# A change to a kernel

A Trainium2 kernel in raw Bass. Each change is traced through the code before it is run; then its result is given, and at the end why.

## The inputs

From the reference program:

~~~python
D_MODEL = 2048
BATCH = 1
SEQ = 256
DEPTH = 1
GDN_HEAD_DIM = 128
GDN_HEADS = D_MODEL // GDN_HEAD_DIM
GDN_WIDTH = GDN_HEADS * GDN_HEAD_DIM
CONV_K = 4
CHUNK = 64
SWA_HEAD_DIM = 64
SWA_Q_HEADS = D_MODEL // SWA_HEAD_DIM
SWA_KV_HEADS = SWA_Q_HEADS // 8
SWA_Q_WIDTH = SWA_Q_HEADS * SWA_HEAD_DIM
SWA_KV_WIDTH = SWA_KV_HEADS * SWA_HEAD_DIM
WINDOW = 128
N_BRANCH = 2
D_FF = 4 * D_MODEL
PROJ_SIZES = (3 * GDN_WIDTH, GDN_WIDTH, GDN_HEADS, GDN_HEADS, SWA_Q_WIDTH, SWA_KV_WIDTH, SWA_KV_WIDTH, N_BRANCH * D_MODEL)
D_IN = 3 * GDN_WIDTH + GDN_WIDTH + 2 * GDN_HEADS + SWA_Q_WIDTH + 2 * SWA_KV_WIDTH + N_BRANCH * D_MODEL
NORM_EPS = 1e-6
kernel_name = "hybrid_gdn_swa_gated_parallel_trunk"
_drawn_inputs = setup_inputs
def setup_inputs(seed: int = 0) -> dict:
    key = jax.random.key(seed)
    ks = jax.random.split(key, 16)
    f32 = jnp.float32
    nrm = lambda k, shape, scale: jax.random.normal(k, shape, f32) * scale
    dt = jnp.exp(jax.random.uniform(ks[5], (DEPTH, GDN_HEADS), f32, np.log(1e-3), np.log(1e-1)))
    return {
        "x": jax.random.normal(ks[0], (BATCH, SEQ, D_MODEL), f32),
        "norm1_g": 1.0 + nrm(ks[1], (DEPTH, D_MODEL), 0.02),
        "w_in": nrm(ks[2], (DEPTH, D_MODEL, D_IN), D_MODEL ** -0.5),
        "conv_w": nrm(ks[3], (DEPTH, CONV_K, 3 * GDN_WIDTH), CONV_K ** -0.5),
        "a_log": jnp.log(jax.random.uniform(ks[4], (DEPTH, GDN_HEADS), f32, 1.0, 16.0)),
        "dt_bias": dt + jnp.log(-jnp.expm1(-dt)),
        "gdn_norm_g": 1.0 + nrm(ks[6], (DEPTH, GDN_HEAD_DIM), 0.02),
        "attn_sinks": nrm(ks[7], (DEPTH, SWA_Q_HEADS), 0.5),
        "w_branch_gdn": nrm(ks[8], (DEPTH, GDN_WIDTH, D_MODEL), GDN_WIDTH ** -0.5),
        "w_branch_swa": nrm(ks[9], (DEPTH, SWA_Q_WIDTH, D_MODEL), SWA_Q_WIDTH ** -0.5),
        "w_out": nrm(ks[10], (DEPTH, D_MODEL, D_MODEL), D_MODEL ** -0.5),
        "norm2_g": 1.0 + nrm(ks[11], (DEPTH, D_MODEL), 0.02),
        "w_ff_up": nrm(ks[12], (DEPTH, D_MODEL, D_FF), D_MODEL ** -0.5),
        "w_ff_down": nrm(ks[13], (DEPTH, D_FF, D_MODEL), D_FF ** -0.5),
        "final_norm_g": 1.0 + nrm(ks[14], (D_MODEL,), 0.02),
    }
def setup_inputs(seed=0):
    import zlib
    import numpy as np
    out = dict(_drawn_inputs(seed))
    spreads = {}
    factors = {'norm1_g': 4.347,
     'gdn_norm_g': 8.0,
     'attn_sinks': 142.203,
     'norm2_g': 12.745,
     'final_norm_g': 21.416}
    for name, (base, spread) in spreads.items():
        noise = np.random.default_rng([zlib.crc32(name.encode()), seed]).standard_normal(out[name].shape)
        drawn = base * np.exp(spread * noise) if base else spread * noise
        out[name] = jnp.asarray(drawn.astype(out[name].dtype))
    for name, factor in factors.items():
        out[name] = (out[name] * factor).astype(out[name].dtype)
    return out
~~~

## The kernel

This version passes the check below. Parts that the changes do not touch are left out, as marked.

~~~python
from contextlib import ExitStack
import concourse.bass as bass
from concourse import mybir
import numpy as np
ALU = mybir.AluOpType
ACT = mybir.ActivationFunctionType
F32 = mybir.dt.float32
F32R = mybir.dt.float32r
AX_X = mybir.AxisListType.X
P = 128
T = 256
NT = T // P
D = 2048
KT = D // P
DFF = 4 * D
NB = 512
HG = 4
NG = 4
C = 64
NCH = T // C
U = NT * HG
HQ = 8
CK = 2
CPO = KT // CK
# ... lines 25 to 28 left out
LEVELS = 5
# ... lines 30 to 34 left out
FF_UP, FF_DOWN = 8, 4
CH_FF = OUT_FF * CPO
CH_HALF = FF_UP * CPO + FF_DOWN * 2 * CPO
N_CHUNKS = CH_FF + 2 * CH_HALF
G, BETA, BHALF, K_OUT, Q_OUT, K_DEC, DCOL, CHDEC0, CHDEC1 = range(9)
M_AT, M_X, M_U, M_V, M_B0, M_B1, M_KQ = range(7)
# ... lines 41 to 56 left out
DVE_TAPS = {ITEM_K: (-3, 0, 0), ITEM_Q: (8, 8, 16), ITEM_V: (31, 31, 31)}
DVE_SILU = {ITEM_K: 5, ITEM_Q: 16, ITEM_V: 33}
DVE_ROWS, DVE_NK, DVE_KQ, DVE_KK, DVE_EYE, DVE_KQM, DVE_NQ, DVE_VB, DVE_Z = 4, 7, 11, 14, 17, 19, 22, 35, 38
DVE_INV = (21, 21, 24, 31, 34)
DVE_RH, DVE_O, DVE_S = (37, 41, 49, 52), (38, 45, 49, 56), (38, 47, 52, None)
# ... lines 62 to 68 stand in the diff
            return where.enter_context(nc.sbuf_tensor(name, shape, dt))
        def sem(name):
            return ctx.enter_context(nc.semaphore(name))
        masks = sb("masks_sb", [P, 5 * P + 12 * C])
        colp = sb("colp_sb", [P, 48 * 4 + 2 * KT + 3])
# ... lines 74 to 88 left out
        with ExitStack() as mixers:
            og_hi = sb("og_hi", [P, KT, T], F32R, mixers)
            og_lo = sb("og_lo", [P, KT, T], F32R, mixers)
            with ExitStack() as gdn:
                rawg = sb("rawg", [P, 4, NT, NB], where=gdn)
                cT = sb("cT", [P, HG, T], where=gdn)
# ... lines 95 to 98 left out
                zs = sb("zs", [P, HG, T], where=gdn)
                mats = sb("mats", [P, 7, U, C], where=gdn)
                solve = sb("solve", [P, U, 2, C], where=gdn)
# ... lines 102 to 106 left out
            with ExitStack() as swa:
                os_hi = sb("os_hi", [P, KT, T], F32R, swa)
                os_lo = sb("os_lo", [P, KT, T], F32R, swa)
                gb = sb("gb", [P, NT, NB], where=swa)
                qfix = sb("qfix", [P, NT, NB], where=swa)
                qTs = sb("qTs", [P, 4, T], where=swa)
                kfix = sb("kfix", [P, T], where=swa)
                vfix = sb("vfix", [P, NT, C], where=swa)
                dist = sb("dist_sb", [P, 3 * P], where=swa)
# ... lines 116 to 122 stand in the diff
                lsum = sb("lsum", [P, HQ, 2], where=swa)
                esink = sb("esink", [P, HQ, 2], where=swa)
        with ExitStack() as mlp:
            act_hi = sb("act_hi", [P, 32, T], F32R, mlp)
            act_lo = sb("act_lo", [P, 32, T], F32R, mlp)
            rbuf = sb("rbuf", [P, 2, NT, NB], where=mlp)
            nat = sb("nat", [P, NT, D], where=mlp)
            fgain = sb("fgain_sb", [P, D], where=mlp)
        acc = ctx.enter_context(nc.psum_tensor("acc", [P, 2, NT, NB], F32))
        J = ctx.enter_context(nc.psum_tensor("J", [P, 4, NB], F32))
# ... lines 133 to 143 left out
        Q_SCALE, GATE_SCALE = 3, 4
        RH = mats[:, M_B0].rearrange("p u c -> p (u c)")
        VO = mats[:, M_V].rearrange("p u c -> p (u c)")
        qnT, vbT = (a[:].rearrange("p t n -> p (t n)").rearrange("p (h t) -> p h t", h=HG) for a in (qn, vb))
        zs2 = zs[:].rearrange("p h t -> p (h t)")
# ... lines 149 to 152 left out
        def halves():
            return [(slice(ck * C, ck * C + C), slice((1 - ck) * C, (2 - ck) * C)) for ck in range(2)]
        qn3, kn3, vb3 = (a[:].rearrange("p t (h e) -> p (t h) e", h=HG) for a in (qn, kn, vb))
        cT2 = cT[:].rearrange("p h t -> p (h t)")
        cTu = cT[:].rearrange("p h (t e) -> p (h t) e", t=NT)
        nat1 = rawg[:].rearrange("p a t n -> p (a t n)").rearrange("p (t d) -> p t d", t=NT)
        w_ba_sb = zs[:].rearrange("p h t -> p (h t)")[:, 0:512]
        ba = vb[:].rearrange("p t n -> p (t n)")
        baT = kn[0:32, 0, 0:T]
# ... lines 162 to 167 stand in the diff
        def wide(a, n):
            return a.unsqueeze(2).broadcast_to([a.shape[0], a.shape[1], n])
        def over(a, n):
            return a.unsqueeze(1).broadcast_to([a.shape[0], n, a.shape[1]])
        step_begun = sem("step_begun")
        ident_in, colp_in = sem("ident_in"), sem("colp_in")
        params_in, x_in, x_back, raw_in = sem("params_in"), [sem(f"x_in{i}") for i in range(4)], [sem(f"x_back{i}") for i in range(4)], [sem(f"raw_in{i}") for i in range(RING)]
        hi_ready, lo_ready, chunk_used = sem("hi_ready"), sem("lo_ready"), sem("chunk_used")
        ssq_x, sum_link, sum_ready, half_ready, r_x = (
            sem(n) for n in ("ssq_x", "sum_link", "sum_ready", "half_ready", "r_x"))
        turn_T, turn_hi, turn_lo = sem("turn_T"), sem("turn_hi"), sem("turn_lo")
        wba_ready, ba_done, baT_ready, ba_T, ba_link, ba_act = (
            sem(n) for n in ("wba_ready", "ba_done", "baT_ready", "ba_T", "ba_link", "ba_act"))
        g_ready, decay_done, sc_ready = sem("g_ready"), sem("decay_done"), sem("sc_ready")
        rawg_a, rawg_d, cw_ready, par_ready = sem("rawg_a"), sem("rawg_d"), sem("cw_ready"), sem("par_ready")
        front_T, conv_0, conv_tap, tanh_done, silu_done, back_T = (
            sem(n) for n in ("front_T", "conv_0", "conv_tap", "tanh_done", "silu_done", "back_T"))
        vb_done, nsq_done, nssq_done, nr_link, nr_done, norm_done = (
            sem(n) for n in ("vb_done", "nsq_done", "nssq_done", "nr_link", "nr_done", "norm_done"))
        qk_T, kq_a, kq_d = sem("qk_T"), sem("kq_a"), sem("kq_d")
# ... lines 188 to 195 stand in the diff
        osq_done, ossq_done, or_done, on_done, o_T, og_hi_done, og_lo_done = (
            sem(n) for n in ("osq_done", "ossq_done", "or_done", "on_done", "o_T", "og_hi_done", "og_lo_done"))
        kv_a, kv_d, kv_T, kT_done, sq_a, sq_d = (sem(n) for n in ("kv_a", "kv_d", "kv_T", "kT_done", "sq_a", "sq_d"))
        dist_in, qfix_done, fix_done, q_T, qT_a, qT_d = (
# ... lines 200 to 207 stand in the diff
        x_added, y_dve, y_act, y_out = sem("x_added"), sem("y_dve"), sem("y_act"), sem("y_out")
        half_used, half_added, nat_ready, nat_link = (sem(n) for n in ("half_used", "half_added", "nat_ready", "nat_link"))
        block = ctx.enter_context(nc.Block())
        @block.sync
        def _(sp):
# ... lines 213 to 237 left out
        def _(pe):
            mm, tr = nc.tensor.matmul, nc.tensor.transpose
# ... lines 240 to 245 left out
            def by_halves(c0, par, aT_hi, aT_lo, nch):
                for t in range(NT):
                    for c in range(nch - RING, nch):
                        if t == 0:
                            pe.wait_ge(lo_ready, c0 + (c + 1))
# ... lines 251 to 253 left out
            def output(c0, par, aT_hi, aT_lo, free, jobs=None, nch=CPO, h0=0, before=None, end=None, fine=None):
                for c in range(nch if end is None else end):
                    if before:
                        before(c)
                    pe.wait_ge(lo_ready, c0 + (c + 1))
                    if c == 0:
                        for s_free, v in free:
                            if not isinstance(v, int) or v > 0:
                                pe.wait_ge(s_free, v)
                    for k in range(CK):
                        for t in range(NT):
                            last = product(par, t, aT_hi, aT_lo, c, k, c == 0 and k == 0, c == nch - 1 and k == CK - 1)
                            if k == CK - 1 and t == NT - 1:
                                last.then_inc(chunk_used, 1)
                            if fine:
                                fine(NT * (h0 + c * CK + k) + t)
                        if jobs:
                            jobs(h0 + c * CK + k)
            def bank(k, i, src):
# ... lines 273 to 282 left out
            def turn_group(src, b0, sem_, dst_cols=None):
                for m in range(HG):
                    for t in range(NT):
                        ins = tr(J[:, b0 + m // 2, (m % 2) * T + t * P:(m % 2) * T + (t + 1) * P],
                                 src[:, t, m * P:(m + 1) * P], ident)
                ins.then_inc(sem_, 1)
            def k_step(s, g):
                if s == PE_FRONT[ITEM_K]:
# ... lines 291 to 293 left out
                    turn_group(rawg[:, ITEM_K], BANK[ITEM_K], front_T)
                if s == PE_BACK[ITEM_K]:
                    pe.wait_ge(silu_done, 4 * g + 1)
                    for t in range(NT):
# ... lines 298 to 310 stand in the diff
                    t, hd = divmod(u, HG)
                    for ck in range(2):
                        c = 2 * t + ck
                        kc = kq[:, hd, c * P + ck * C:c * P + ck * C + C]
                        oc = kq[:, hd, c * P + (1 - ck) * C:c * P + (1 - ck) * C + C] if other else kc
                        ins = mm(J[ck * C:ck * C + C, bank, u * C:(u + 1) * C], kc, oc, start=True, stop=True)
                ins.then_inc(done, 1)
            def gdn_step(s, g):
                k_step(s, g)
                if s == PE_ROWS:
# ... lines 321 to 323 left out
                    mm(J[:, 3], chunk_ones, mat(M_B1), start=True, stop=True).then_inc(rows_done, 1)
# ... lines 325 to 339 left out
                if s == PE_KQ:
                    pe.wait_ge(silu_done, 4 * g + 2)
                    inner(3, True, kqp_done)
                if s == PE_BACK[ITEM_Q]:
                    pe.wait_ge(kqm_done, g + 1)
# ... lines 345 to 353 left out
                if s == PE_BACK[ITEM_V]:
                    pe.wait_ge(silu_done, 4 * g + 3)
                    for t in range(NT):
                        for m in range(HG):
                            ins = tr(J[:, 2 + t, m * P:(m + 1) * P], cT[:, m, t * P:(t + 1) * P], ident)
                    ins.then_inc(back_T, 1)
                for lv in range(LEVELS):
                    if s == PE_INV_V[lv]:
                        pe.wait_ge(bt_ready, LEVELS * g + (lv + 1))
                        if lv:
                            pe.wait_ge(inv_done, LEVELS * g + lv)
# ... lines 365 to 382 stand in the diff
                    if s == PE_P1[c]:
                        pe.wait_ge(s_ready, NCH * g + (c + 1))
                        pe.wait_ge(silu_done, 4 * g + 2)
                        if c:
                            pe.wait_ge(o_done, NCH * g + (NCH + c))
                        for hd in range(HG):
                            ins = mm(J[:, 0, hd * P:(hd + 1) * P], kq[:, hd, c * P:(c + 1) * P], S[:, hd],
# ... lines 390 to 410 left out
            def swa_step(h, j):
                if h == 3:
                    pe.wait_ge(qfix_done, j + 1)
                    pe.wait_ge(fix_done, j + 1)
                    turn_group(qfix, 0, q_T)
                for i in range(PAIRS):
                    if h == PV[i]:
# ... lines 418 to 433 stand in the diff
                            for b in range(3):
                                ins = tr(J[:, 2 + pb, b * P:(b + 1) * P], prob[:, pb, b * P:(b + 1) * P], ident)
                        ins.then_inc(p_T, 1)
                for i in range(PAIRS):
                    if h == SCORE[i]:
# ... lines 439 to 442 left out
                        else:
                            pe.wait_ge(bias_done, PAIRS * j + i)
                        for pb in range(2):
                            r = slice(pb * C, pb * C + C)
# ... lines 447 to 455 stand in the diff
                    pe.wait_ge(wba_ready, 2)
                    for kt in range(KT):
                        w = slice(kt * 32, (kt + 1) * 32)
                        o = J[0:32, 1, 0:T]
                        mm(o, wba_hi[:, w], hT_hi[:, kt, :], start=(kt == 0), stop=False)
                        mm(o, wba_lo[:, w], hT_hi[:, kt, :], start=False, stop=False)
# ... lines 462 to 526 left out
            def mix1(j):
                c0 = j * (2 * CPO) + OUT_MIX1 * CPO
                output(c0, 1, hT_hi, hT_lo, [(gate_done, j)], lambda h: swa_step(h, j), h0=0)
                output(c0 + CPO, 0, og_hi, og_lo, [(sq_a, 4), (sq_d, 4), (merged, j)], lambda h: swa_step(h, j), h0=16)
            mix1(0)
            with pe.Fori(1, 4) as j:
                mix1(j)
            for j in range(4):
# ... lines 535 to 541 stand in the diff
                       turn_pair(2, i - 1, x_added, i) if i else turn_last(1, merged, 8),
                       before=turned_by(1) if i == 0 else None)
            def up_out(p, c0, prev, free, before=None, first=None):
                def job(h):
                    if first is not None:
# ... lines 547 to 553 left out
            for hf in range(2):
                c0, r0, x0 = CH_FF + hf * CH_HALF, FF_UP * hf, 4 + 4 * hf
# ... lines 556 to 577 left out
        def _(act):
            A = nc.scalar.activation
            def split(q, k):
# ... lines 581 to 586 left out
                A(w_hi[:, slot], raw[:, slot], ACT.Copy).then_inc(hi_ready, 1)
            def output(q0, jobs, epilogue, nch=CPO, h0=0, turned=None):
                for c in range(nch):
                    split(q0, c + AHEAD)
                    if turned is not None and c + 2 < CPO:
                        turn(turned, c + 2)
                    for k in range(CK):
                        if jobs:
                            jobs(h0 + c * CK + k)
                epilogue()
            def turn(k, i):
                dst = og_hi if k == 1 else hT_hi
                act.wait_ge(turn_T, 8 * k + i + 1)
                if k == 1:
                    A(dst[:, 2 * i:2 * i + 2, :], J[:, i % 4].rearrange("p (a t) -> p a t", a=2), ACT.Copy,
                      scale=0.5).then_inc(turn_hi, 1)
                    return
                for kk in range(2):
                    ins = A(dst[:, 2 * i + kk, :], J[:, i % 4, kk * T:(kk + 1) * T], ACT.Copy,
                            scale=gain_cols[k][:, 2 * i + kk:2 * i + kk + 1])
# ... lines 607 to 626 left out
            def conv(n, g, dst):
                act.wait_ge(front_T, 3 * g + (n + 1))
                for m in range(HG):
                    ins = A(dst[:, m], J[:, BANK[n] + m // 2, (m % 2) * T:(m % 2 + 1) * T], ACT.Copy,
                            scale=cwg[:, n, m, 3:4])
# ... lines 632 to 638 left out
            def k_step(h, g):
# ... lines 640 to 642 left out
                if h == ACT_TANH[ITEM_K]:
                    act.wait_ge(conv_tap, 9 * g + 3)
                    A(vbT, cT[:], ACT.Tanh, scale=0.5).then_inc(tanh_done, 1)
                if h == ACT_NSQ[ITEM_K]:
                    norm_squares(ITEM_K, g, kn3, 0)
            def gdn_step(h, g):
                k_step(h, g)
                if h == ACT_EXP:
# ... lines 651 to 653 left out
                    A(mat(M_B0), J[:, 3].rearrange("p (u c) -> p u c", u=U), ACT.Copy).then_inc(exp_done, 1)
# ... lines 655 to 661 left out
                if h == ACT_KQ:
                    act.wait_ge(qk_T, g + 1)
                    dst = kq[:, :, 0:T].rearrange("p h (a c) -> p h a c", a=4)[:, :, 0:4:3]
                    A(dst, J[:, 0].rearrange("p (h a c) -> p h a c", h=HG, a=2), ACT.Copy).then_inc(kq_a, 1)
                if h == ACT_TANH[ITEM_Q]:
                    act.wait_ge(conv_tap, 9 * g + 6)
                    A(vbT, qnT, ACT.Tanh, scale=0.5).then_inc(tanh_done, 1)
                if h == ACT_NSQ[ITEM_Q]:
                    norm_squares(ITEM_Q, g, qn3, 1)
                if h == ACT_CONV[ITEM_V]:
# ... lines 672 to 692 stand in the diff
                        act.wait_ge(p2_done, NCH * g + (c + 1))
                        A(VO, J[:, 1], ACT.Copy).then_inc(vo_done, 1)
                for t in range(NT):
                    if h == ACT_OSQ[t]:
                        act.wait_ge(qt_done, g + 1)
# ... lines 698 to 709 left out
            def swa_step(h, j):
                if h == 0:
                    act.wait_ge(sq_d, 4)
                    act.wait_ge(sq_a, 4)
                    A(qfix[:], xres[:, :, bass.ds(j * NB, NB)], ACT.Copy).then_inc(qfix_done, 1)
                if h == 3:
                    act.wait_ge(q_T, j + 1)
                    A(qTs[:, 0:2], J[:, 0].rearrange("p (a t) -> p a t", a=2), ACT.Copy).then_inc(qT_a, 1)
                for i in range(PAIRS):
                    if h == EXPS[i]:
                        act.wait_ge(negm_done, PAIRS * j + (i + 1))
                        if i:
                            act.wait_ge(p_T, PAIRS * j + i)
                        for pb in range(2):
                            s = 2 * i + pb
                            A(prob[:, pb, 0:P], sbuf_s[:, pb, 0:P], ACT.Exp, bias=negm[:, s, 0:1], accum_out=lsum[:, s, 0:1])
                            A(prob[:, pb, P:3 * P], sbuf_s[:, pb, P:3 * P], ACT.Exp, bias=negm[:, s, 1:2],
                              accum_out=lsum[:, s, 1:2])
                            ins = A(esink[:, s], negm[:, s], ACT.Exp, bias=slf[:, 1, s:s + 1])
                        ins.then_inc(exps_done, 1)
# ... lines 730 to 741 stand in the diff
            for k in range(AHEAD):
                split(0, k)
                if k < 2:
                    turn(0, k)
            tb, e, l, ea = ba[:, 64:96], ba[:, 128:160], ba[:, 160:192], ba[:, 192:224]
            ba3 = ba[:, 0:64].rearrange("p (t b h) -> p t b h", t=NT, b=2)
            def decay_step(h):
# ... lines 749 to 753 left out
                if h == 17:
                    act.wait_ge(params_in, 48)
                    A(wba_hi[:], w_ba_sb, ACT.Copy).then_inc(wba_ready, 1)
                if h == 22:
# ... lines 758 to 763 left out
                    A(e, e, ACT.Exp, scale=-1.0).then_inc(ba_act, 1)
# ... lines 765 to 780 left out
            def window(q0, jobs):
                for n in range(4):
                    def ops(n=n):
# ... lines 784 to 789 left out
                        else:
                            A(rawg[:, n, 0], acc[:, n % 2, 0], ACT.Copy, scale=row_scale(0, 0)).then_inc(rawg_a, 1)
# ... lines 792 to 811 left out
            for n in range(5):
                def ops(n=n):
                    if n == 0:
                        act.wait_ge(front_T, 3 * NG - 2)
                        A(kdup[:, 0].rearrange("p (k d c) -> p k d c", k=4, d=2),
                          acc[:, 0, 0, 0:T].rearrange("p (k c) -> p k c", k=4).unsqueeze(2).broadcast_to([P, 4, 2, C]), ACT.Copy,
                          scale=row_scale(0, 0))
                        A(vs[:, 0], acc[:, 0, 0, T:2 * T], ACT.Copy, scale=row_scale(0, 0)).then_inc(kv_a, 1)
                    else:
                        A(xres[:, 0, (n - 1) * NB:n * NB], acc[:, n % 2, 0], ACT.Copy,
                          scale=row_scale(Q_SCALE, 0)).then_inc(sq_a, 1)
                q = (OUT_SWA + n) * (CPO // RING)
                output(q, kv_step, read(q + CPO // RING, ops), h0=16 * n)
            def gate(par, k):
                def ops():
                    if not isinstance(k, int) or k > 0:
                        act.wait_ge(merged, k)
# ... lines 829 to 887 left out
            for t in range(NT):
# ... lines 889 to 892 left out
                A(nat[:, t, 2 * NB:3 * NB], nat[:, t, 2 * NB:3 * NB], ACT.Copy, scale=row_scale(2, t)).then_inc(y_act, 1)
        @block.vector
        def _(dve):
            V = nc.vector
            tt, ts, stt = V.tensor_tensor, V.tensor_scalar, V.scalar_tensor_tensor
            def split(q, k):
# ... lines 899 to 902 left out
                tt(w_lo[:, slot], raw[:, slot], w_hi[:, slot].bitcast(F32), ALU.subtract).then_inc(lo_ready, 1)
            def output(q0, jobs, epilogue, nch=CPO, h0=0, turned=None):
                for c in range(nch):
                    split(q0, c + AHEAD)
                    if turned is not None and c + 2 < CPO:
                        turn(turned, c + 2)
                    for k in range(CK):
                        if jobs:
                            jobs(h0 + c * CK + k)
                epilogue()
            def turn(k, i):
                hi, lo = (og_hi, og_lo) if k == 1 else (hT_hi, hT_lo)
# ... lines 915 to 931 left out
            def k_step(h, g):
                if h == DVE_CW:
                    V.tensor_copy(cwg[:], conv_w[:, :, bass.ds(g * HG, HG), :]).then_inc(cw_ready, 1)
# ... lines 935 to 937 left out
                if h == DVE_SILU[ITEM_K]:
                    dve.wait_ge(tanh_done, 4 * g + 1)
                    stt(out=cT[:], in0=vbT, scalar=1.0, in1=cT[:], op0=ALU.add, op1=ALU.mult).then_inc(silu_done, 1)
                if h == DVE_NK:
                    dve.wait_ge(nsq_done, 2 * g + 1)
                    ts(rg[:, 0], rg[:, 0], 1.0, 4 * EPS, ALU.mult, ALU.add).then_inc(nssq_done, 1)
            def gdn_step(h, g):
                if h == DVE_PAR:
                    dve.wait_ge(sc_ready, 1)
                    dve.wait_ge(ba_act, 6)
                    V.tensor_copy(scg[:].rearrange("p k t h -> p (k t) h"),
                                  sc[:].rearrange("p k t h -> p (k t) h")[:, :, bass.ds(g * HG, HG)]).then_inc(par_ready, 1)
                k_step(h, g)
                if h == DVE_ROWS:
                    dve.wait_ge(rows_done, g + 1)
                    tt(mat(M_V), J[:, 2].rearrange("p (u c) -> p u c", u=U), wide(scu(DCOL), C), ALU.subtract).then_inc(x0_link, 1)
                    dve.wait_ge(x0_link, g + 1)
                    ts(mat(M_X), mat(M_V), 0.0, None, ALU.min)
                    ts(mat(M_U), mat(M_V), 0.0, None, ALU.max).then_inc(arg_done, 1)
# ... lines 957 to 959 left out
                    V.tensor_copy(dst, J[:, 1].rearrange("p (h a c) -> p h a c", h=HG, a=2)).then_inc(kq_d, 1)
                if h == DVE_KK:
                    dve.wait_ge(kk_done, g + 1)
                    dve.wait_ge(mask_done, 6 * g + 6)
# ... lines 964 to 974 stand in the diff
                if h == DVE_SILU[ITEM_Q]:
                    dve.wait_ge(tanh_done, 4 * g + 2)
                    dst = kq[:].rearrange("p h (t e) -> p h t e", t=NT)[:, :, :, C:C + P]
                    src, th = (a.rearrange("p h (t e) -> p h t e", t=NT) for a in (qnT, vbT))
                    stt(out=dst, in0=th, scalar=1.0, in1=src, op0=ALU.add, op1=ALU.mult).then_inc(silu_done, 1)
                if h == DVE_KQM:
                    dve.wait_ge(kqp_done, g + 1)
                    dve.wait_ge(mask_done, 6 * g + 1)
                    tt(mat(M_KQ), J[:, 3].rearrange("p (u c) -> p u c", u=U), mat(M_KQ), ALU.mult).then_inc(kqm_done, 1)
                if h == DVE_NQ:
                    dve.wait_ge(nsq_done, 2 * g + 2)
                    f = 4 * EPS * P
                    for r, to in halves():
                        ins = ts(rg[to, 3], rg[r, 1], f, 4 * EPS * f, ALU.mult, ALU.add)
                    ins.then_inc(nq_done, 1)
                for s in (1, 2, 3):
                    if h == DVE_TAPS[ITEM_V][s - 1]:
# ... lines 992 to 998 stand in the diff
                        ins = tt(vb3[:, t * HG:(t + 1) * HG], J[:, 2 + t].rearrange("p (h e) -> p h e", h=HG),
                                 wide(scu(BHALF)[:, t * HG:(t + 1) * HG], P), ALU.mult)
                    ins.then_inc(vb_done, 1)
                if h == DVE_Z:
                    dve.wait_ge(tanh_done, 4 * g + 4)
                    stt(out=zs2, in0=zs2, scalar=1.0, in1=z_raw, op0=ALU.add, op1=ALU.mult).then_inc(silu_done, 1)
                for lv in range(LEVELS):
                    if h == DVE_INV[lv]:
                        dve.wait_ge(zpass, LEVELS * g + (lv + 1))
# ... lines 1008 to 1018 stand in the diff
                    t, ck = divmod(c, 2)
                    kr, qr = slice(ck * C, ck * C + C), slice((1 - ck) * C, (2 - ck) * C)
                    if h == DVE_RH[c]:
                        dve.wait_ge(p1_done, NCH * g + (c + 1))
# ... lines 1023 to 1043 left out
                if h == DVE_OSUM:
                    dve.wait_ge(osq_done, 2 * g + 2)
                    dve.wait_ge(nq_done, g + 1)
                    stt(out=rg[:, 2], in0=rg[:, 2], scalar=4.0 / P, in1=rg[:, 3], op0=ALU.mult, op1=ALU.add).then_inc(ossq_done, 1)
                if h == DVE_OSCALE:
                    dve.wait_ge(or_done, g + 1)
                    dve.wait_ge(silu_done, 4 * g + 4)
# ... lines 1051 to 1053 left out
                if h == DVE_OT:
                    dve.wait_ge(o_T, g + 1)
                    for b in range(2):
# ... lines 1057 to 1059 left out
                        hi, lo = (o[:, heads, :].rearrange("p h (t a c) -> p (h t) a c", t=NT, a=2) for o in (og_hi, og_lo))
# ... lines 1061 to 1064 left out
            def swa_step(h, j):
                if h == 0:
# ... lines 1067 to 1070 left out
                    V.tensor_copy(slf[:], rowp[:, 64:128].rearrange("p (a n) -> p a n", a=2)[:, :, bass.ds(j * HQ, HQ)]).then_inc(fix_done, 1)
# ... lines 1072 to 1074 left out
                for i in range(PAIRS):
                    pair = slice(2 * i, 2 * i + 2)
                    if h == SCORE[i]:
                        dve.wait_ge(score_done, PAIRS * j + (i + 1))
# ... lines 1079 to 1081 left out
                        else:
                            dve.wait_ge(exps_done, PAIRS * j + i)
# ... lines 1084 to 1086 left out
                        ins.then_inc(bias_done, 1)
                        dve.wait_ge(bias_done, PAIRS * j + (i + 1))
                        V.tensor_reduce(r3[:, pair], sbuf_s[:].rearrange("p s (a k) -> p s a k", a=3), AX_X, ALU.max).then_inc(max_link, 1)
                        dve.wait_ge(max_link, j * HQ + (2 * i + 1))
                        tt(r3[:, pair, 1:2], r3[:, pair, 1:2], r3[:, pair, 2:3], ALU.max).then_inc(max_link, 1)
                        dve.wait_ge(max_link, j * HQ + (2 * i + 2))
                        for n in (2 * i, 2 * i + 1):
                            ins = ts(negm[:, n], r3[:, n, 0:2], slf[:, 1, n:n + 1], -1.0, ALU.max, ALU.mult)
# ... lines 1095 to 1115 stand in the diff
                dve.wait_ge(sum_link, k + 1)
                ts(stat[:, 0:2], stat[:, 0:2], 1.0 / D, EPS, ALU.mult, ALU.add).then_inc(sum_ready, 1)
            def turn_last(k, then=None):
                def job(h):
                    if h == 4 or h == 6:
# ... lines 1121 to 1136 left out
            def decay_step(h):
                if h == 15:
                    row_sums(0)
                if h == 17:
                    dve.wait_ge(wba_ready, 1)
                    tt(wba_lo[:], w_ba_sb, wba_hi[:].bitcast(F32), ALU.subtract).then_inc(wba_ready, 1)
# ... lines 1143 to 1145 left out
                if h == 22:
# ... lines 1147 to 1151 left out
                    tt(a2.rearrange("p (t h) -> p t h", t=NT), ba3[:, :, 1], dt_bias.rearrange("p (t h) -> p t h", t=NT),
                       ALU.add).then_inc(ba_link, 1)
                    dve.wait_ge(ba_link, 2)
                    ts(mx, a2, 0.0, None, ALU.max).then_inc(ba_link, 1)
                    dve.wait_ge(ba_act, 4)
                    dve.wait_ge(ba_link, 3)
                    tt(mx, mx, l, ALU.add).then_inc(ba_link, 1)
                    dve.wait_ge(ba_link, 4)
                    stt(out=flat(G), in0=mx, scalar=-1.0, in1=ea, op0=ALU.mult, op1=ALU.mult).then_inc(g_ready, 1)
                    ts(flat(BETA), tb, 0.5, 0.5, ALU.mult, ALU.add)
                    ts(flat(BHALF), tb, 0.25, 0.25, ALU.mult, ALU.add).then_inc(ba_link, 1)
                    dve.wait_ge(g_ready, 1)
                    for ck in range(2):
                        ts(flat(CHDEC0 + ck), flat(G), chunk_sel[:, ck:ck + 1], None, ALU.mult).then_inc(g_ready, 1)
                if h == 32:
                    dve.wait_ge(ba_act, 5)
                    dve.wait_ge(ba_link, 5)
                    tt(flat(K_DEC), J[:, 1, 32:64], flat(DCOL), ALU.subtract).then_inc(ba_link, 1)
# ... lines 1170 to 1178 left out
            def window(q0, jobs):
                for n in range(4):
                    def ops(n=n):
# ... lines 1182 to 1187 left out
                        else:
                            ts(rawg[:, n, 1], acc[:, n % 2, 1], row_scale(0, 1), None, ALU.mult).then_inc(rawg_d, 1)
# ... lines 1190 to 1202 left out
            for n in range(5):
                def ops(n=n):
                    if n == 0:
# ... lines 1206 to 1209 left out
                        ts(vs[:, 1], acc[:, 0, 1, T:2 * T], row_scale(0, 1), None, ALU.mult).then_inc(kv_d, 1)
# ... lines 1211 to 1215 left out
            with dve.Fori(0, 4) as j:
                q = j * 4 + OUT_MIX1 * 2
                def merge():
# ... lines 1219 to 1223 left out
                    ins.then_inc(merged, 1)
                output(q, lambda h: swa_step(h, j), lambda: None, h0=0)
                output(q + 2, lambda h: swa_step(h, j), read(q + 4, merge), h0=16)
            for j in range(4):
                q = j * 4 + OUT_MIX2 * 2
                def merge(j=j):
# ... lines 1230 to 1235 left out
                    tt(dst, dst, gb[:], ALU.add).then_inc(merged, 1)
# ... lines 1237 to 1288 left out
            for t in range(NT):
                dve.wait_ge(half_used, t + 1)
                tt(xres[:, t, w3], xres[:, t, w3], acc[:, 1 - (FF_DOWN - 1) % 2, t], ALU.add).then_inc(half_added, 1)
# ... lines 1292 to 1304 left out
        def _(pool):
            tt, ts = nc.gpsimd.tensor_tensor, nc.gpsimd.tensor_scalar
# ... lines 1307 to 1362 left out
    same = (p[:, None] // C) == (p[None, :] // C)
# ... lines 1364 to 1369 left out
    for lv in range(LEVELS):
# ... lines 1371 to 1379 left out
def kernel(**inputs):
# ... lines 1381 to 1414 left out
    rows = [_np.tile(a["dt_bias"][0], 2), _np.tile(a["a_log"][0], 2), slopes, a["attn_sinks"][0]]
# ... lines 1416 to 1433 left out
~~~

## The check

Each version is built for the chip and then run in the instruction-level simulator with its race detector on. The run must end, and the outputs must be finite and agree with the reference within bounds. A version can fail by a data race, a semaphore race, a deadlock, NaN or inf, wrong values, a read of memory that it has not written, or a refusal by the build. The simulator fills memory that was never written with NaN and refuses most reads of bytes that still belong to an earlier tile. The race detector takes semaphore waits and drains, with what follows from them, as order. Queue order serves between TensorE's matmuls and transposes, except in the row-tile case below; on another engine it does not order a compute instruction's write after an earlier compute instruction's read, whatever the distance. It also counts as data races, when nothing orders them, two engines on one PSUM bank and 32-partition quadrant, reads included; two matmuls from different row tiles of one tiling mode into one bank and quadrant; and two Pool instructions in which different Q7 cores both read or both write the same 16 partitions, the cores being counted from each operand's start partition. A wait on an engine's compute instruction covers its earlier compute instructions. Most reads of SBUF or PSUM bytes last written under another tensor's name are refused, padding included.

## Change 1, to the kernel above

~~~diff
--- before.py
+++ after.py
@@ -62,7 +62,8 @@
 DVE_OSUM, DVE_OSCALE, DVE_OT = 59, 59, 63
 STEPS, HALVES = 64, 128
 PAIRS = HQ // 2
-SCORE, EXPS, PTURN, PV = (4, 10, 16, 22), (6, 12, 18, 24), (10, 16, 22, 27), (16, 22, 27, 30)
+SCORE, EXPS, PNORM = (4, 11, 17, 23), (6, 13, 19, 25), (9, 15, 21, 26)
+PTURN, PV = (11, 17, 23, 29), (17, 23, 29, 31)
 def hybrid_trunk(nc, x, weights, w_ba, colp_d, rowp_d, masks_d, dist_d, fgain_d, out):
     with ExitStack() as ctx:
         def sb(name, shape, dt=F32, where=ctx):
@@ -116,7 +117,6 @@
                 sbuf_s = sb("sbuf_s", [P, 2, 3 * P], where=swa)
                 prob = sb("prob", [P, 2, 3 * P], where=swa)
                 probT = sb("probT", [P, 2, 3 * P], where=swa)
-                oS = sb("oS", [P, NT, NB], where=swa)
                 slf = sb("slf", [P, 2, HQ], where=swa)
                 r3 = sb("r3", [P, HQ, 3], where=swa)
                 negm = sb("negm", [P, HQ, 2], where=swa)
@@ -162,6 +162,7 @@
         kdup = rawg[:, 0]
         def mat(i):
             return mats[:, i]
+        uq = zs2[:, 0:U * C].rearrange("p (u c) -> p u c", u=U)
         osq = [mat(i).rearrange("p (h a) c -> p h (a c)", h=HG) for i in (M_KQ, M_AT)]
         def scu(kind):
             return scg[:, kind].rearrange("p t h -> p (t h)")
@@ -188,8 +189,8 @@
         nq_done = sem("nq_done")
         rows_rhs, rows_done, arg_done, exp_done, mask_done = (
             sem(n) for n in ("rows_rhs", "rows_done", "arg_done", "exp_done", "mask_done"))
-        kk_done, kqp_done, kqm_done, at_ready, x0_link, xu_link, u0_ready, bt_ready, vpass, vcopy, zpass, inv_done = (
-            sem(n) for n in ("kk_done", "kqp_done", "kqm_done", "at_ready", "x0_link", "xu_link", "u0_ready", "bt_ready", "vpass", "vcopy", "zpass", "inv_done"))
+        kk_done, kqp_done, kqm_done, at_ready, x0_link, xu_link, u0_ready, bt_ready, vpass, vcopy, zpass, inv_done, x_odd = (
+            sem(n) for n in ("kk_done", "kqp_done", "kqm_done", "at_ready", "x0_link", "xu_link", "u0_ready", "bt_ready", "vpass", "vcopy", "zpass", "inv_done", "x_odd"))
         qt_done, qt_copied, kdec_done = sem("qt_done"), sem("qt_copied"), sem("kdec_done")
         s_ready, p1_done, rh_done, p2_done, vo_done, o_done, p3_done = (
             sem(n) for n in ("s_ready", "p1_done", "rh_done", "p2_done", "vo_done", "o_done", "p3_done"))
@@ -200,8 +201,8 @@
             sem(n) for n in ("dist_in", "qfix_done", "fix_done", "q_T", "qT_a", "qT_d"))
         score_done, bias_done, max_link, negm_done, exps_done = (
             sem(n) for n in ("score_done", "bias_done", "max_link", "negm_done", "exps_done"))
-        p_T, pT_copied, pv_done, l_link, oS_done = (sem(n) for n in ("p_T", "pT_copied", "pv_done", "l_link", "oS_done"))
-        oS_T, os_hi_done, os_lo_done = sem("oS_T"), sem("os_hi_done"), sem("os_lo_done")
+        p_T, pT_copied, pv_done, l_link, prob_done = (sem(n) for n in ("p_T", "pT_copied", "pv_done", "l_link", "prob_done"))
+        os_hi_done, os_lo_done = sem("os_hi_done"), sem("os_lo_done")
         gate_done, merged, merge_link = sem("gate_done"), sem("merged"), sem("merge_link")
         relu_done, relu_sq, up_T, act_hi_done, act_lo_done = (
             sem(n) for n in ("relu_done", "relu_sq", "up_T", "act_hi_done", "act_lo_done"))
@@ -298,13 +299,38 @@
                         for m in range(HG):
                             ins = tr(J[:, t, m * P:(m + 1) * P], cT[:, m, t * P:(t + 1) * P], ident)
                     ins.then_inc(back_T, 1)
-            def per_chunk(bank, lhs, rhs, done):
-                for u in range(U):
+            def rows(half):
+                return slice(half * C, half * C + C)
+            def spread(even, odd, lhs, rhs, done):
+                for a in range(U // 2):
+                    for b, bank in enumerate((even, odd)):
+                        for ck in range(2):
+                            r, to = rows(ck), rows(ck ^ b)
+                            ins = mm(J[to, bank, a * C:(a + 1) * C], lhs[r, 2 * a + b], rhs[r, 2 * a + b],
+                                     start=True, stop=True)
+                ins.then_inc(done, 1)
+            def both(n, done):
+                def x_part(u, ck):
+                    r, at = rows(ck), rows(ck ^ (u % 2))
+                    return mm(J[r, 1, u * C:(u + 1) * C], uq[at, u], mats[at, M_V, u], start=True, stop=True)
+                def u_part(u, ck):
+                    at = rows(ck ^ (u % 2))
+                    return mm(J[at, 0, u * C:(u + 1) * C], mats[at, M_V, u], uq[at, u], start=True, stop=True)
+                for a in range(U // 2):
                     for ck in range(2):
-                        r = slice(ck * C, ck * C + C)
-                        ins = mm(J[r, bank, u * C:(u + 1) * C], lhs[r, u], rhs[r, u], start=True, stop=True)
-                if done is not None:
-                    ins.then_inc(done, 1)
+                        ins = x_part(2 * a + 1, ck)
+                    for ck in range(2):
+                        u_part(2 * a, ck)
+                ins.then_inc(x_odd, 1)
+                for a in range(U // 2):
+                    for ck in range(2):
+                        u_part(2 * a + 1, ck)
+                pe.wait_ge(x_odd, n)
+                pe.sem_inc(step_begun, 1)
+                for a in range(U // 2):
+                    for ck in range(2):
+                        ins = x_part(2 * a, ck)
+                ins.then_inc(done, 1)
             def inner(bank, other, done):
                 pe.sem_inc(step_begun, 1)
                 for u in range(U):
@@ -365,18 +391,17 @@
                         else:
                             pe.wait_ge(u0_ready, g + 1)
                         pe.sem_inc(step_begun, 1)
-                        per_chunk(0, mat(M_B0 + lv % 2), mat(M_X), vpass)
+                        spread(0, 1, mat(M_B0 + lv % 2), mat(M_X), vpass)
                     if s == PE_INV_U[lv]:
                         pe.wait_ge(vcopy, LEVELS * g + (lv + 1))
                         pe.sem_inc(step_begun, 1)
-                        per_chunk(1, mat(M_U), mat(M_V), None)
-                        per_chunk(0, mat(M_V), mat(M_U), zpass)
+                        both(LEVELS * g + (lv + 1), zpass)
                 if s == PE_QT:
                     pe.wait_ge(inv_done, LEVELS * (g + 1))
                     pe.wait_ge(vb_done, g + 1)
                     pe.wait_ge(kqm_done, g + 1)
                     pe.sem_inc(step_begun, 1)
-                    per_chunk(3, mat(M_X), mat(M_KQ), qt_done)
+                    spread(3, 2, mat(M_X), mat(M_KQ), qt_done)
                 for c in range(NCH):
                     t, ck = divmod(c, 2)
                     kr = slice(ck * C, ck * C + C)
@@ -418,16 +443,16 @@
                         pe.wait_ge(pT_copied, PAIRS * j + (i + 1))
                         pe.wait_ge(bias_done, PAIRS * j + min(i + 2, PAIRS))
                         if i:
-                            pe.wait_ge(oS_done, PAIRS * j + i)
-                        for pb in range(2):
-                            o = J[:, pb, 3 * P:4 * P]
-                            mm(o[:, 0:C], probT[:, pb, 0:P], vfix[:, 0], start=True, stop=True)
-                            mm(o[:, C:P], probT[:, pb, P:2 * P], vfix[:, 0], start=True, stop=False)
-                            ins = mm(o[:, C:P], probT[:, pb, 2 * P:3 * P], vfix[:, 1], start=False, stop=True)
+                            pe.wait_ge(os_lo_done, PAIRS * j + i)
+                        for t in range(NT):
+                            for s in range(t + 1):
+                                for pb in range(2):
+                                    ins = mm(J[pb * C:(pb + 1) * C, t, 3 * P:4 * P], vfix[:, s],
+                                             probT[:, pb, (t + s) * P:(t + s + 1) * P], start=(s == 0), stop=(s == t))
                         ins.then_inc(pv_done, 1)
                 for i in range(PAIRS):
                     if h == PTURN[i]:
-                        pe.wait_ge(exps_done, PAIRS * j + (i + 1))
+                        pe.wait_ge(prob_done, PAIRS * j + (i + 1))
                         if i:
                             pe.wait_ge(pT_copied, PAIRS * j + i)
                         for pb in range(2):
@@ -447,9 +472,6 @@
                             mm(J[:, pb, 0:P], qTs[r, i, 0:P], kfix[r, 0:P], start=True, stop=True)
                             ins = mm(J[:, pb, P:3 * P], qTs[r, i, P:T], kfix[r, 0:T], start=True, stop=True)
                         ins.then_inc(score_done, 1)
-                if h == 31:
-                    pe.wait_ge(oS_done, PAIRS * (j + 1))
-                    turn_group(oS, 0, oS_T)
             def decay_step(h):
                 if h == 19:
                     pe.wait_ge(params_in, 48)
@@ -535,7 +557,7 @@
                 c0 = j * (2 * CPO) + OUT_MIX2 * CPO
                 output(c0, 1, hT_hi, hT_lo, [(gate_done, j + 4)],
                        turn_pair(1, j - 1, merged, 4 + j) if j else None)
-                output(c0 + CPO, 0, os_hi, os_lo, [(merged, j + 4), (os_lo_done, 4)])
+                output(c0 + CPO, 0, os_hi, os_lo, [(merged, j + 4), (os_lo_done, 4 * PAIRS)])
             for i in range(4):
                 free = [(gate_done, 8)] if i == 0 else [(merged, 8)] if i == 1 else [(x_added, i - 1)]
                 output((OUT_WO + i) * CPO, 1 - i % 2, og_hi, og_lo, free,
@@ -672,21 +694,25 @@
                     conv(ITEM_V, g, cT)
                 if h == ACT_TANH[ITEM_V]:
                     act.wait_ge(conv_tap, 9 * g + 9)
-                    A(zs[:], cT[:], ACT.Tanh, scale=0.5).then_inc(tanh_done, 1)
+                    A(vbT, cT[:], ACT.Tanh, scale=0.5).then_inc(tanh_done, 1)
                 for lv in range(LEVELS):
                     if h == ACT_INV[lv]:
                         act.wait_ge(vpass, LEVELS * g + (lv + 1))
-                        A(mat(M_V), J[:, 0].rearrange("p (u c) -> p u c", u=U), ACT.Copy).then_inc(vcopy, 1)
+                        A(mat(M_V).rearrange("p (a b) c -> p b a c", b=2),
+                          J[:, 0:2, 0:U * C // 2].rearrange("p b (a c) -> p b a c", c=C), ACT.Copy).then_inc(vcopy, 1)
                 if h == ACT_Z:
                     act.wait_ge(silu_done, 4 * g + 3)
+                    act.wait_ge(inv_done, LEVELS * (g + 1))
                     act.wait_ge(rawg_a, 4 * g + 4)
                     act.wait_ge(rawg_d, 4 * g + 4)
                     A(zs2, z_raw, ACT.Tanh, scale=0.5).then_inc(tanh_done, 1)
                 if h == ACT_QT:
                     act.wait_ge(qt_done, g + 1)
-                    for ck in range(2):
-                        r = slice(ck * C, ck * C + C)
-                        ins = A(solve[r, :, 1 - ck], J[r, 3].rearrange("p (u c) -> p u c", u=U), ACT.Copy)
+                    for b, bank in enumerate((3, 2)):
+                        for ck in range(2):
+                            r, at = halves()[ck][0], halves()[ck ^ b][0]
+                            ins = A(solve[r, b::2, 1 - ck], J[at, bank, 0:U * C // 2].rearrange("p (a c) -> p a c", c=C),
+                                    ACT.Copy)
                     ins.then_inc(qt_copied, 1)
                 for c in range(NCH):
                     if h == ACT_VO[c]:
@@ -730,12 +756,15 @@
                 for i in range(PAIRS):
                     if h == PTURN[i]:
                         act.wait_ge(p_T, PAIRS * j + (i + 1))
+                        if i or not isinstance(j, int):
+                            act.wait_ge(pv_done, PAIRS * j + i)
                         A(probT[:], J[:, 2:4, 0:3 * P], ACT.Copy).then_inc(pT_copied, 1)
-                if h == 31:
-                    act.wait_ge(oS_T, j + 1)
-                    for b in range(2):
-                        ins = A(os_hi[:, bass.ds(j * 4 + 2 * b, 2), :], J[:, b].rearrange("p (a t) -> p a t", a=2), ACT.Copy)
-                    ins.then_inc(os_hi_done, 1)
+                for i in range(PAIRS):
+                    if h == PV[i]:
+                        act.wait_ge(pv_done, PAIRS * j + (i + 1))
+                        act.wait_ge(bias_done, PAIRS * j + min(i + 3, PAIRS))
+                        A(os_hi[:, bass.ds(PAIRS * j + i, 1), :].rearrange("p a (t q) -> p (a t) q", t=NT),
+                          J[:, 0:2, 3 * P:4 * P], ACT.Copy).then_inc(os_hi_done, 1)
             act.dma_start(masks[:, 0:P], masks_d[:, 0:P]).then_inc(ident_in, 16)
             act.dma_start(colp[:], colp_d).then_inc(colp_in, 16)
             act.wait_ge(colp_in, 16)
@@ -964,11 +993,14 @@
                     kk = J[:, 0].rearrange("p (u c) -> p u c", u=U)
                     tt(mat(M_AT), kk, mat(M_B1), ALU.mult).then_inc(at_ready, 1)
                     tt(mat(M_X), kk, mat(M_V), ALU.mult)
-                    tt(mat(M_U), kk, mat(M_U), ALU.mult).then_inc(xu_link, 1)
+                    tt(uq[:, 0::2], kk[:, 0::2], mats[:, M_U, 0::2], ALU.mult)
+                    for r, to in halves():
+                        ins = tt(uq[to, 1::2], kk[r, 1::2], mats[r, M_U, 1::2], ALU.mult)
+                    ins.then_inc(xu_link, 1)
                 if h == DVE_EYE:
                     dve.wait_ge(xu_link, g + 1)
                     tt(mat(M_X), mat(M_X), over(eye64, U), ALU.add)
-                    tt(mat(M_U), mat(M_U), over(eye64, U), ALU.add).then_inc(u0_ready, 1)
+                    tt(uq, uq, over(eye64, U), ALU.add).then_inc(u0_ready, 1)
                 for s in (1, 2, 3):
                     if h == DVE_TAPS[ITEM_Q][s - 1]:
                         tap(ITEM_Q, s, g, qnT)
@@ -992,7 +1024,7 @@
                         tap(ITEM_V, s, g, cT)
                 if h == DVE_SILU[ITEM_V]:
                     dve.wait_ge(tanh_done, 4 * g + 3)
-                    stt(out=cT[:], in0=zs[:], scalar=1.0, in1=cT[:], op0=ALU.add, op1=ALU.mult).then_inc(silu_done, 1)
+                    stt(out=cT[:], in0=vbT, scalar=1.0, in1=cT[:], op0=ALU.add, op1=ALU.mult).then_inc(silu_done, 1)
                 if h == DVE_VB:
                     dve.wait_ge(back_T, 3 * g + 3)
                     for t in range(NT):
@@ -1008,11 +1040,12 @@
                         tt(mat(M_X), mat(M_X), J[:, 1].rearrange("p (u c) -> p u c", u=U), ALU.subtract)
                         z = J[:, 0].rearrange("p (u c) -> p u c", u=U)
                         if lv < LEVELS - 1:
-                            tt(mat(M_U), mat(M_U), z, ALU.subtract).then_inc(inv_done, 1)
+                            tt(uq, uq, z, ALU.subtract).then_inc(inv_done, 1)
                             continue
-                        for ck in range(2):
-                            r = slice(ck * C, ck * C + C)
-                            ins = tt(solve[r, :, ck], mats[r, M_U], z[r], ALU.subtract)
+                        for b in range(2):
+                            for ck in range(2):
+                                r, at = halves()[ck][0], halves()[ck ^ b][0]
+                                ins = tt(solve[r, b::2, ck], uq[at, b::2], z[at, b::2], ALU.subtract)
                         ins.then_inc(inv_done, 1)
                         V.memset(S[:], 0.0).then_inc(s_ready, 1)
                 for c in range(NCH):
@@ -1095,21 +1128,21 @@
                         ins.then_inc(negm_done, 1)
                 for i in range(PAIRS):
                     pair = slice(2 * i, 2 * i + 2)
-                    if h == PV[i]:
-                        dve.wait_ge(pv_done, PAIRS * j + (i + 1))
+                    if h == PNORM[i]:
+                        dve.wait_ge(exps_done, PAIRS * j + (i + 1))
                         tt(lsum[:, pair], lsum[:, pair], esink[:, pair], ALU.add).then_inc(l_link, 1)
                         dve.wait_ge(l_link, j * HQ + (2 * i + 1))
                         V.reciprocal(lsum[:, pair], lsum[:, pair]).then_inc(l_link, 1)
                         dve.wait_ge(l_link, j * HQ + (2 * i + 2))
-                        tt(oS[:, :, 2 * i * C:(2 * i + 2) * C].rearrange("p t (s c) -> p s t c", s=2),
-                           J[:, 0:2, 3 * P:4 * P].rearrange("p s (t c) -> p s t c", t=NT),
-                           lsum[:, pair].unsqueeze(3).broadcast_to([P, 2, NT, C]), ALU.mult).then_inc(oS_done, 1)
-                if h == 31:
-                    dve.wait_ge(os_hi_done, j + 1)
-                    for b in range(2):
-                        ins = tt(os_lo[:, bass.ds(j * 4 + 2 * b, 2), :], J[:, b].rearrange("p (a t) -> p a t", a=2),
-                                 os_hi[:, bass.ds(j * 4 + 2 * b, 2), :].bitcast(F32), ALU.subtract)
-                    ins.then_inc(os_lo_done, 1)
+                        for pb in range(2):
+                            for t, keys in ((0, slice(0, P)), (1, slice(P, 3 * P))):
+                                ins = ts(prob[:, pb, keys], prob[:, pb, keys], lsum[:, 2 * i + pb, t:t + 1], None, ALU.mult)
+                        ins.then_inc(prob_done, 1)
+                    if h == PV[i]:
+                        dve.wait_ge(os_hi_done, PAIRS * j + (i + 1))
+                        hi, lo = (o[:, bass.ds(PAIRS * j + i, 1), :].rearrange("p a (t q) -> p (a t) q", t=NT)
+                                  for o in (os_hi, os_lo))
+                        tt(lo, J[:, 0:2, 3 * P:4 * P], hi.bitcast(F32), ALU.subtract).then_inc(os_lo_done, 1)
             def row_sums(k):
                 dve.wait_ge(ssq_x, 4 * k + 8)
                 V.tensor_reduce(stat[:, 0:2], part[:], AX_X, ALU.add).then_inc(sum_link, 1)
~~~

### Trace

**Step 1. Hunks in order.**
- Step constants: SCORE (4,11,17,23), EXPS (6,13,19,25), new PNORM (9,15,21,26), PTURN (11,17,23,29), PV (17,23,29,31).
- `oS` removed; `uq` added as columns 0:512 of `zs2`, shape [128,8,64].
- Semaphores: `x_odd` and `prob_done` added; `oS_done` and `oS_T` removed.
- PE: `per_chunk` replaced by `spread` (two banks) and `both` (banks 0, 1, `x_odd`). PE_QT uses banks 3 and 2.
- PE PV: writes `J[pb*64.., t, 384:512]`, waits `os_lo_done`. PTURN waits `prob_done`. The h==31 turn is removed. The mix2 wait becomes `os_lo_done` 16.
- ACT: tanh of V goes to `vbT`; the INV copy reads banks 0:2; ACT_Z waits `inv_done`; QT reads banks 3, 2; the `probT` copy waits `pv_done`; the `os_hi` copy moves to PV.
- DVE: KK, EYE and INV use `uq`; SILU of V reads `vbT`; PNORM scales `prob` in place; `os_lo` is written at PV.

**Step 2. `spread`, row tiles.** For b=0 the outputs are `J[0:64, even]` from rows 0:64 and `J[64:128, even]` from rows 64:128. For b=1 they are `J[64:128, odd]` from rows 0:64 and `J[0:64, odd]` from rows 64:128. Each bank half receives one row tile only. The ACT copy puts bank b, block a at u=2a+b, so odd u of `M_V` has swapped halves. This matches `uq[to, 1::2]` from DVE_KK and `at = rows(ck ^ (u % 2))`.

**Step 3. `both`, bank 1.** Odd `x_part` writes `J[r,1]` from the opposite row tile; even `x_part` writes `J[r,1]` from the same row tile. Do two row tiles meet unordered in one quadrant? The odd ones end with `ins.then_inc(x_odd, 1)`, carried by the last odd `x_part` (`u_part` is not assigned to `ins`). `pe.wait_ge(x_odd, n)` with n = 5g+lv+1 precedes the even ones: 1 at g=0, lv=0; 13 at g=2, lv=2; 20 at the end. One increment per call matches these values.

In bank 0, `u_part` reads rows `at` and writes `J[at,0]`, a fixed tile per half. Against `spread`, which writes bank 1 from swapped tiles: `both` waits `vcopy`, which follows `vpass`; the next `spread` waits `inv_done`, which follows `zpass`. Those waits close both directions.

**Step 4. `step_begun`.** `both` adds one `pe.sem_inc(step_begun, 1)` per level, 20 in all. No printed line waits on `step_begun`. The lines that might are left out, so nothing is concluded from it.

**Step 5. Bank 2 at PE_QT.** DVE_VB reads `J[:, 2 + t]` and increments `vb_done`; PE_QT waits `vb_done, g + 1` before writing. ACT reads bank 2 after `qt_done`. The next printed writers of bank 2 are the V back-turn and rows of the following group; the chunk lines 390 to 410 are left out.

**Step 6. `uq` inside `zs`.** The first write is DVE_KK at step 14. The last users of `zs` before it are the DVE output scaling of the earlier group and, for the first group, `w_ba_sb` at decay step 17. DVE_KK waits `kk_done`, which PE raises after `inner`; the PE waits between are partly left out. All 128 partitions and all 8 u are written before EYE, which waits `xu_link`. ACT_Z overwrites `zs2` only after `inv_done` 5(g+1), which follows the last DVE read of `uq` and, through `zpass`, the PE reads. DVE_INV[4]=34 lies before DVE_Z=38, so no cycle arises.

The operands `kk[r]` (PSUM) and `mats[r]` share a start partition. In `tt(solve[r..], uq[at..], z[at..])` there is one SBUF input and one PSUM input. A shifted output partition also appears in `ts(rg[to, 3], rg[r, 1], ...)`; both inputs here are legal and start together.

**Step 7. `vbT` for V.** ACT writes it after `conv_tap, 9g+9` (taps at step 31). That wait covers the earlier DVE read of `vbT` in SILU of Q (step 16). DVE reads it after `tanh_done, 4g+3`. DVE_VB then writes `vb3` after `back_T, 3g+3`, which PE raises after `silu_done, 4g+3`. The write is thereby ordered after the read.

**Step 8. SWA counters, j=0.** Within a step PE runs PV, PTURN, SCORE; ACT runs EXPS, PTURN, PV; DVE runs SCORE, then PNORM and PV.
- h=4: score 0, bias 1. h=6: exps 1. h=9: `prob_done` 1. h=11: `p_T` 1, score 1, `pT_copied` 1 (`pv_done` ≥ 0), bias 2.
- h=13: exps 2. h=15: `prob_done` 2. h=17: PV0 needs `pT_copied` 1 and bias 2; PTURN1 follows; SCORE2 needs bias 2; DVE bias 3 needs exps 2.
- ACT at 17 copies `probT` after `pv_done` 1, then `os_hi` after bias 3; DVE then writes `os_lo` (1).
- h=23: PV1 needs `os_lo_done` 1, bias 3; ACT needs bias 4, raised by DVE SCORE3 in the same step.
- h=29: PV2 needs `os_lo_done` 2. h=31: PV3 needs 3; final values 4. After j=3, `os_lo_done` is 16, equal to `4 * PAIRS`.
No wait asks for a value raised later than its own step, so the printed waits form no cycle.

**Step 9. Banks 0 and 1 in SWA.** SCORE writes columns 0:384 of `J[:, pb]`, all 128 partitions; the new ACT and DVE reads take columns 384:512 of the same banks. The Trainium skill, "PSUM — Partial Sum Buffer", states that two engines on one bank and quadrant collide even at disjoint columns.
- ACT `os_hi` of pair i waits bias min(i+3,4): this follows SCORE(i+2) on PE and its DVE bias read. Closed.
- PV(i+1) waits `os_lo_done`, which follows `os_hi_done`. SCORE3 at h=23 comes after PV1 in PE order, hence after pair 0's reads. For pair 1, ACT waits bias 4, after SCORE3.
- PV0 against DVE bias of SCORE1: PE waits bias 2. PV1 waits bias 3, PV2 bias 4.
All pairs inside one j are ordered.

**Step 10. The boundary from j to j+1.** At h=3 PE runs `turn_group(qfix, 0, q_T)` into banks 0 and 1, after `qfix_done` and `fix_done`, j+1. ACT raises `qfix_done` at h=0, after its `os_hi` copy of h=31; DVE raises `fix_done` at h=0, after its `os_lo` read. A wait on an engine's compute instruction covers its earlier compute instructions, so both reads precede the turn. The removed h==31 block carried only `oS_done` and `oS_T`.

**Step 11. `prob`, `lsum`, `probT`.** ACT rewrites `prob` at EXPS after `p_T` (i>0), which follows `prob_done`. For i=0 of the next j, `negm_done` comes from DVE after PNORM3, and PTURN3 precedes SCORE0 on PE. `lsum` is accumulated by ACT, read at PNORM after `exps_done`. `probT` is rewritten after `pv_done` 4j+i. In-place `ts` takes `lsum` after `l_link` 2i+2.

**Step 12. PV values.** Output is `vfix[:, s].T @ probT`, [64,128], at partitions pb*64. For t=0 the block is 0 (start and stop). For t=1, s=0 uses block 1 and s=1 block 2, as before. The two pb groups lie in different quadrants, so one `start` leaves the other's bits alone. The result is features by queries, stored at `os_hi[:, 4j+i]`, the layout the old turn gave (m = pair). The float32r destinations keep the old form.

**Step 13. Weighing.** No printed line yields a certain fault. The riskiest new access is the ACT read of `J[:, 0:2, 384:512]` beside SCORE writes, closed by `act.wait_ge(bias_done, PAIRS * j + min(i + 3, PAIRS))`; next is bank 1 in `both`, closed by `x_odd`. Residual risk lies in bank 2 after ACT_QT and the first write of `uq`, whose ordering lines are left out. The forecast is a pass.

Verdict before the run: it passes the check (chance of passing: 66 in 100).

### Result

The version passed the check.

## Why change 1 passed

A near version failed with a data race:

~~~text
PsumBankConflict: PSUM bank conflict (core 0): PE WRITE(J) and the earlier PE WRITE(J) both use PSUM bank 5, partitions 0-31, and nothing orders them: the earlier instruction is PE instruction #715 and engine PE is only synchronized with PE instructions through #693. PSUM collision: two Tensor Engine matmuls from different row tiles (stationary operands at SBUF partitions 64 and 0, tiling mode 64x64) write the same PSUM bank quadrant (partitions 0-63 and 0-63) without ordering. The PE array runs different row tiles of one tiling mode concurrently; on trn2 this is NRT error 1004 (PSUM_COLLISION) at 4 or more fp32 columns per matmul and silently wrong sums at 1-2 columns.
[cut]
~~~

From that version to this one:

~~~diff
--- before.py
+++ after.py
@@ -190,6 +190,6 @@
         rows_rhs, rows_done, arg_done, exp_done, mask_done = (
             sem(n) for n in ("rows_rhs", "rows_done", "arg_done", "exp_done", "mask_done"))
-        kk_done, kqp_done, kqm_done, at_ready, x0_link, xu_link, u0_ready, bt_ready, vpass, vcopy, zpass, inv_done = (
-            sem(n) for n in ("kk_done", "kqp_done", "kqm_done", "at_ready", "x0_link", "xu_link", "u0_ready", "bt_ready", "vpass", "vcopy", "zpass", "inv_done"))
+        kk_done, kqp_done, kqm_done, at_ready, x0_link, xu_link, u0_ready, bt_ready, vpass, vcopy, zpass, inv_done, x_odd = (
+            sem(n) for n in ("kk_done", "kqp_done", "kqm_done", "at_ready", "x0_link", "xu_link", "u0_ready", "bt_ready", "vpass", "vcopy", "zpass", "inv_done", "x_odd"))
         qt_done, qt_copied, kdec_done = sem("qt_done"), sem("qt_copied"), sem("kdec_done")
         s_ready, p1_done, rh_done, p2_done, vo_done, o_done, p3_done = (
@@ -310,5 +310,5 @@
                                      start=True, stop=True)
                 ins.then_inc(done, 1)
-            def both(done):
+            def both(n, done):
                 def x_part(u, ck):
                     r, at = rows(ck), rows(ck ^ (u % 2))
@@ -319,12 +319,16 @@
                 for a in range(U // 2):
                     for ck in range(2):
-                        x_part(2 * a + 1, ck)
+                        ins = x_part(2 * a + 1, ck)
                     for ck in range(2):
                         u_part(2 * a, ck)
+                ins.then_inc(x_odd, 1)
                 for a in range(U // 2):
                     for ck in range(2):
-                        x_part(2 * a, ck)
+                        u_part(2 * a + 1, ck)
+                pe.wait_ge(x_odd, n)
+                pe.sem_inc(step_begun, 1)
+                for a in range(U // 2):
                     for ck in range(2):
-                        ins = u_part(2 * a + 1, ck)
+                        ins = x_part(2 * a, ck)
                 ins.then_inc(done, 1)
             def inner(bank, other, done):
@@ -392,5 +396,5 @@
                         pe.wait_ge(vcopy, LEVELS * g + (lv + 1))
                         pe.sem_inc(step_begun, 1)
-                        both(zpass)
+                        both(LEVELS * g + (lv + 1), zpass)
                 if s == PE_QT:
                     pe.wait_ge(inv_done, LEVELS * (g + 1))
~~~

The place most exposed is PSUM bank 1 of `J` in `both`. `x_part` writes `J[r, 1, ...]` from operands at `rows(ck ^ (u % 2))`. Odd u therefore fills `J[0:64, 1]` from SBUF partitions 64:128, and even u fills the same partitions from 0:64. Two row tiles share one bank and quadrant.

The near version issued even `x_part` after odd `x_part` with only queue order between them. The message reports this: two PE writes to `J`, stationary operands at partitions 64 and 0, both onto partitions 0-63, PE synchronized only through #693 while the earlier write is #715. `acc` holds 2 × 2 × 512 fp32 columns, four banks, and `J` holds the other four. Since the message puts `J` on bank 5, `J` occupies banks 4 to 7, and bank 5 is `J[:, 1]`.

The rule comes from the message and from the Trainium skill, "PSUM — Partial Sum Buffer": different row tiles of one tiling mode must not write one bank and quadrant at once, and software has to order them. Both give error 1004 on trn2.

The passing version closes it with `ins.then_inc(x_odd, 1)` on the last odd `x_part` and `pe.wait_ge(x_odd, n)` before the even ones, n = `LEVELS * g + (lv + 1)`, 1 to 20. In bank 0, `u_part` reads and writes the same `at`, so each half sees one row tile. The passing kernel's `per_chunk` was safe the same way. Neither version's behaviour on a chip was run.

The trace in hindsight. Step 3 decided it: it found the two row tiles on bank 1 and closed them with `pe.wait_ge(x_odd, n)`; the values 1, 13 and 20 recount correctly.

Step 5 is false in one place: "next printed writers of bank 2 are the V back-turn and rows of the following group". The printed rows matmul writes `J[:, 3]`, bank 3; its neighbours are left out. `DVE_ROWS` reads `J[:, 2]` after `rows_done`, so a rows write to bank 2 is implied, but it is not printed.

Steps 4, 5 and 6 rested on left-out lines, as did step 8 at the SCORE waits for i=0. The pass settles, for the simulator only, the doubts on bank 2 after ACT_QT, the first write of `uq` and the extra `step_begun` increments.

To carry over. When a change makes 64-row matmuls write a PSUM half other than the half their operands start in, list the operand start partition of every matmul for each bank and output half. Wherever it changes between matmuls of one tiling mode, look for an explicit drain of PE or a semaphore wait from which the earlier matmul's completion follows, as with `x_odd`, or with `vcopy`, which follows `vpass`.
